# A change to a kernel

A Trainium2 kernel in raw Bass. Each change is traced through the code before it is run; then its result is given, and at the end why.

## The inputs

From the reference program:

~~~python
D_MODEL = 1024
BATCH = 1
SEQ = 256
DEPTH = 2
N_MIXERS = 2
N_META = 16
GDN_HEADS = 8
GDN_HEAD_DIM = 128
GDN_WIDTH = GDN_HEADS * GDN_HEAD_DIM
GDN_CONV = 4
CHUNK = 64
META_PAD = (-N_META) % CHUNK
SC_WIDTH = D_MODEL
SC_CONV = 3
D_FF = 2816
FFN_CONV = 3
N_LAYERS_A = (DEPTH + 1) // 2
N_LAYERS_B = DEPTH // 2
ALPHA = (2.0 * DEPTH) ** 0.25
BETA_INIT = (8.0 * DEPTH) ** -0.25
LN_EPS = 1e-5
RMS_EPS = 1e-6
L2_EPS = 1e-6
DEPTH_2 = 1
FOURIER_GROUPS = 4
FOURIER_WIDTH = D_MODEL // 2
FOURIER_GROUP_DIM = FOURIER_WIDTH // FOURIER_GROUPS
MLA_HEADS = 8
QK_NOPE_DIM = 64
QK_ROPE_DIM = 32
V_HEAD_DIM = (D_MODEL // 2) // MLA_HEADS
Q_LORA_RANK = 384
KV_LORA_RANK = 256
Q_BLOCK = 128
ROPE_THETA = 10000.0
NORM_EPS = 1e-6
N_ADA = 9
W_IN_COLS = FOURIER_WIDTH + Q_LORA_RANK + KV_LORA_RANK + QK_ROPE_DIM + 2 * D_MODEL
SPLIT_1 = FOURIER_WIDTH
SPLIT_2 = SPLIT_1 + Q_LORA_RANK
SPLIT_3 = SPLIT_2 + KV_LORA_RANK
SPLIT_4 = SPLIT_3 + QK_ROPE_DIM
_drawn_inputs = setup_inputs
def setup_inputs(seed=0):
    out = dict(first_inputs(seed))
    for name, value in second_inputs(seed + 1).items():
        if name != "x":
            out[name + "_2"] = value
    return out
def setup_inputs(seed=0):
    import zlib
    import numpy as np
    out = dict(_drawn_inputs(seed))
    spreads = {}
    factors = {'a_norm': 8.0,
     'ada_b_2': 4.644,
     'ffn1_norm_2': 8.0,
     'mix_norm_2': 8.0,
     'q_norm_2': 8.0,
     'w_q_up_2': 8.0,
     'kv_norm_2': 8.0,
     'w_kv_up_2': 4.573,
     'w_mla_out_2': 4.599,
     'ffn2_norm_2': 64.0,
     'final_norm_2': 8.847}
    for name, (base, spread) in spreads.items():
        noise = np.random.default_rng([zlib.crc32(name.encode()), seed]).standard_normal(out[name].shape)
        drawn = base * np.exp(spread * noise) if base else spread * noise
        out[name] = __import__('jax').numpy.asarray(drawn.astype(out[name].dtype))
    for name, factor in factors.items():
        out[name] = (out[name] * factor).astype(out[name].dtype)
    return out
~~~

## The kernel

This version passes the check below. Parts that the changes do not touch are left out, as marked.

~~~python
from contextlib import ExitStack
import numpy as np
import concourse.bass as bass
from concourse import mybir
F32 = mybir.dt.float32
F32R = mybir.dt.float32r
I32 = mybir.dt.int32
ALU = mybir.AluOpType
ACT = mybir.ActivationFunctionType
AX = mybir.AxisListType
P = 128
D = 1024
KT = D // P
SEQ = 256
META = 16
TOK = SEQ + META
D_FF = 2816
FT = D_FF // P
HEADS = 8
NBLK = 2 * HEADS + 1
MB = NBLK - 1
GROUPS = [(0, 4), (4, 4), (8, 4), (12, 4), (16, 1)]
ALPHA = (2.0 * 2) ** 0.25
LN_EPS, RMS_EPS, L2_EPS, NORM_EPS = 1e-5, 1e-6, 1e-6, 1e-6
SM_SCALE = 96 ** -0.5
PI_IN = float(np.nextafter(np.float32(np.pi), np.float32(0)))
TWO_PI = (6.28125, 0.0019350051879882812, 3.019916050e-7)
LEVELS = 7
N_A = 262
N_F0 = 260
N_B = 258
N_F1 = 256
SLOTS = 4
SLOT_BLOCKS = FT // 2
U_V, U_Z = 2 * KT, 3 * KT
U_FIRST, U_NEXT = (U_V, U_V + 1, U_V + 2), U_V + 3
class Phase:
    def __init__(self, name, first, units, blocks):
        self.name, self.first, self.units, self.blocks = name, first, units, blocks
def plan():
    first, out = 0, []
    for name, units, blocks in [
        ("a_in", 32, KT), ("a_out", 8, KT), ("up0", 2 * FT, KT), ("down0", 16, SLOT_BLOCKS),
        ("b_cx", 16, KT), ("b_gate", 8, KT), ("b_out", 8, KT), ("up1", 2 * FT, KT), ("down1", 16, SLOT_BLOCKS),
        ("up2", 2 * FT, KT), ("down2", 16, SLOT_BLOCKS), ("mix", 48, KT),
        ("up3", 2 * FT, KT), ("down3", 16, SLOT_BLOCKS),
    ]:
# ... lines 48 to 50 left out
PHASES = plan()
PH = {p.name: p for p in PHASES}
UNITS = PHASES[-1].first + PHASES[-1].units
BLOCKS_AFTER = {p.name: q.blocks for p, q in zip(PHASES, PHASES[1:])}
ADA_OPS = 9 * KT
ADA_AT = {"up0": 0, "down0": FT, "b_cx": FT + 16, "b_gate": FT + 24, "up1": FT + 28}
CONV_AT = {"up0": 0, "b_cx": FT, "up1": FT + KT}
GATE_AT = {"up0": 0, "up1": FT, "up2": 2 * FT, "up3": 3 * FT}
LATE_AT = {"up2": 0, "up3": FT}
Y_AT = {0: 0, 1: KT, 2: 2 * KT, 3: 3 * KT, 5: 4 * KT, 7: 5 * KT}
N_SH = SEQ + 2
HID_AT = {"up0": 0, "b_gate": FT, "up1": FT + KT, "up2": 2 * FT + KT, "up3": 3 * FT + KT}
SUMS_AT = {i: i * KT for i in range(8)}
X_LAT, X_UF, X_GA, X_Q, X_K, X_V, X_GB, X_GC, X_FO, X_MO, X_OUT = 1, 6, 10, 14, 17, 19, 20, 28, 32, 36, 40
RHS_AT = {"x": 0, "gdn": 8, "ln0": 16, "ln1": 24, "ln2": 32, "rms0": 40, "rms1": 48, "rms2": 56}
C_IDENT, C_MEAN, C_ONES, C_CAUSAL, C_CAUSAL_META, C_SAME_META, C_LEVEL = range(7)
C_PAIR = C_LEVEL
N_CONST = C_LEVEL + LEVELS
# ... lines 69 to 73 left out
V_ACONV = _place(24 * 4)
V_FCONV = _place(2 * FT * 3)
V_BCONV = _place(KT * 3)
V_LN = _place(8 * KT)
V_ANORM = _place(1)
V_ALOG = _place(NBLK)
V_DT = _place(NBLK)
V_HEAD = _place(HEADS)
V_C = _place(KT)
V_ADAB = _place(9 * KT)
V_NORM = _place(4 * KT)
V_QN = _place(3)
V_KVN = _place(2)
V_INVF = _place(1)
V_SIGN = _place(1)
N_VEC = _at
def build(nc, io):
    ctx = ExitStack()
    with ctx:
        sem = lambda name: ctx.enter_context(nc.semaphore(name))
# ... lines 94 to 104 left out
        hf = new("hf", [P, KT, TOK])
        xb_at = spot[0]
        xb = new("xb", [P, KT, TOK])
        hhi = new("hhi", [P, KT, TOK], F32R)
        hlo_at = spot[0]
        hlo = new("hlo", [P, KT, TOK], F32R)
        sqb = at("sqb", [P, KT, TOK], F32, hlo_at)
        arena = spot[0]
        ahi = new("ahi", [P, FT, N_F0], F32R)
        alo = new("alo", [P, FT, N_F0], F32R)
# ... lines 115 to 117 left out
        tb = new("tb", [P, 2, TOK])
        ab = new("ab", [P, 2, TOK])
        sb = new("sb", [P, 2, TOK])
        cm = new("cm", [P, N_CONST, P])
        vec = new("vec", [P, N_VEC])
        small = new("small", [P, 512])
# ... lines 124 to 171 left out
        ps = [ctx.enter_context(nc.psum_tensor(f"ps{i}", [P, 512], F32)) for i in range(8)]
# ... lines 173 to 175 left out
        unit_done = sem("unit_done")
        tiles_read = sem("tiles_read")
# ... lines 178 to 181 left out
        f_tap, f_conv, f_gate, hid_hi, hid_ready = sem("f_tap"), sem("f_conv"), sem("f_gate"), sem("hid_hi"), sem("hid_ready")
        mean_mm, xc_ready, sq_ready, var_mm, y_ready, hf_ready = (sem(n) for n in ("mean_mm", "xc_ready", "sq_ready", "var_mm", "y_ready", "hf_ready"))
        sum_ready, guess_ready, eps_ready = sem("sum_ready"), sem("guess_ready"), sem("eps_ready")
        dve_step, act_step = sem("dve_step"), sem("act_step")
        out_done = sem("out_done")
        sums = sb[:, 1, :]
        ident = cm[:, C_IDENT, :]
        ones = cm[:, C_ONES, :]
        def v1(i):
            return vec[:, i:i + 1] if isinstance(i, int) else vec[:, bass.ds(i, 1)]
# ... lines 192 to 207 left out
        def eps_of(eps):
            c = 316 + (eps == RMS_EPS)
            return small[:, c:c + 1]
        def ln_shift(i):
            return lambda m: col(V_LN + (2 * i + 1) * KT + m)
        def ln_gain(i):
            return lambda m: col(V_LN + 2 * i * KT + m)
# ... lines 215 to 225 left out
        def split_hi(act, t, s, blocks):
            if not blocks:
                return
            act.wait_ge(raw_loaded[s], t * 16 + 16)
            if not isinstance(t, int) or t:
                act.wait_ge(unit_done, t * SLOTS + (s + 1 - SLOTS))
            nc.scalar.activation(whi[:, s, 0:blocks * P], raw[:, s, 0:blocks * P], ACT.Copy).then_inc(hi_split, 1)
        def split_lo(dve, t, s, blocks):
            if not blocks:
                return
            dve.wait_ge(hi_split, t * SLOTS + (s + 1))
            nc.vector.tensor_tensor(wlo[:, s, 0:blocks * P], raw[:, s, 0:blocks * P],
                                    whi[:, s, 0:blocks * P], ALU.subtract).then_inc(lo_split, 1)
        def steps(eng, phase, body):
            t0, n = phase.first // SLOTS, phase.units // SLOTS
            after = BLOCKS_AFTER.get(phase.name, 0)
            whole = n if after == phase.blocks else n - 1
            with eng.Fori(0, whole) as i:
                body(i + t0, i, phase.blocks)
            if whole < n:
                body(n - 1 + t0, n - 1, after)
        def bcast(row, n):
            return row.unsqueeze(1).to_broadcast([P, n, row.shape[-1]])
# ... lines 249 to 255 left out
            def after(self, n=None):
                self.eng.wait_ge(self.s, self.n if n is None else n)
# ... lines 258 to 301 left out
        def _(act):
# ... lines 303 to 398 left out
            act.wait_ge(o_read, 5)
            nc.scalar.activation(ex[:], ot[:], ACT.Square).then_inc(sq_gdn, 1)
            a_z(U_Z + 6)
            a_z(U_Z + 7)
            for h in range(HEADS):
                act.wait_ge(og_ready, h + 1)
                nc.scalar.activation(hhi[:, h, 0:N_A], ogb[:, h, :], ACT.Copy).then_inc(rhs_hi, 1)
            def act_splits(phase):
                def body(t, i, blocks):
                    for s in range(SLOTS):
                        split_hi(act, t + 1, s, blocks)
                steps(act, phase, body)
            def act_hidden(name, n, taps=None):
                def body(t, i, blocks):
                    for p in range(2):
                        s0, s1 = 2 * p, 2 * p + 1
                        j = i * 2 + p
                        act.wait_ge(unit_done, t * SLOTS + (s0 + 1))
                        if taps is not None:
                            c = j + CONV_AT[name]
                            nc.scalar.activation(tb[:, p, 0:n], ps[s0][:, 0:n], ACT.Copy, scale=col(j * 3 + taps)).then_inc(f_tap, 1)
                            split_hi(act, t + 1, s0, blocks)
                            act.wait_ge(f_conv, c * 2 + 2)
                            nc.scalar.activation(sb[:, p, 0:n], tb[:, p, 0:n], ACT.Silu).then_inc(f_gate, 1)
                        else:
                            nc.scalar.activation(sb[:, p, 0:n], ps[s0][:, 0:n], ACT.Silu).then_inc(f_gate, 1)
                            split_hi(act, t + 1, s0, blocks)
                        split_hi(act, t + 1, s1, blocks)
                        act.wait_ge(tiles_read, t * SLOTS + (SLOTS + s0 + 2))
                        nc.scalar.activation(ahi[:, j, 0:n], ab[:, p, 0:n], ACT.Copy).then_inc(hid_hi, 1)
                steps(act, PH[name], body)
            def act_square(m, n, src):
                nc.scalar.activation(sqb[:, m, 0:n], src[:, m, 0:n], ACT.Square).then_inc(sq_ready, 1)
            def act_norm(i, n, eps, shift, version=None, src=None, ready=None):
                mine(nc.scalar.activation(small[:, 314:315], eps_of(eps), ACT.Abs_reciprocal_sqrt))
                if src is not None:
                    for m in range(KT):
                        ready(m)
                        act_square(m, n, src)
                act.wait_ge(var_mm, i + 1)
                nc.scalar.activation(ab[:, 0, 0:n], ps[5][:, 0:n], ACT.Abs_reciprocal_sqrt, bias=eps_of(eps)).then_inc(guess_ready, 1)
                if version:
                    for m in range(KT):
                        act.wait_ge(y_ready, Y_AT[i] + m + 1)
                        nc.scalar.activation(hhi[:, m, 0:n], xb[:, m, 0:n], ACT.Identity, bias=shift(m)).then_inc(rhs_hi, 1)
                if i < 4:
                    for m in range(KT):
                        act.wait_ge(y_ready, Y_AT[i] + m + 1)
                        nc.scalar.activation(hf[:, m, 0:n], xb[:, m, 0:n], ACT.Identity, bias=shift(m)).then_inc(hf_ready, 1)
            def act_ln(i, n, version=None):
                act_norm(i, n, LN_EPS, ln_shift(i), version, xb, lambda m: act.wait_ge(xc_ready, i * KT + m + 1))
            def act_late_norm(i, which, version, ready, squares, left):
                for m in range(KT):
                    ready(m)
                    if m == 0:
                        nc.scalar.activation(hhi[:, :, SEQ:N_SH], shifts(which), ACT.Copy)
                    nc.scalar.activation(hhi[:, m, 0:SEQ], hf[:, m, 0:SEQ], ACT.Copy, scale=a_of(which)(m)).then_inc(rhs_hi, 1)
                for m in left:
                    nc.scalar.activation(squares[:, m, 0:SEQ], hf[:, m, 0:SEQ], ACT.Square).then_inc(sq_ready, 1)
                mine(nc.scalar.activation(small[:, 314:315], eps_of(RMS_EPS), ACT.Abs_reciprocal_sqrt))
                act.wait_ge(var_mm, i + 1)
                nc.scalar.activation(ab[:, 0, 0:SEQ], ps[5][:, 0:SEQ], ACT.Abs_reciprocal_sqrt, bias=eps_of(RMS_EPS)).then_inc(guess_ready, 1)
            def act_hidden_late(name):
                def body(t, i, blocks):
                    for p in range(2):
                        s0, s1 = 2 * p, 2 * p + 1
                        j = i * 2 + p
                        split_hi(act, t + 1, s0, blocks)
                        act.wait_ge(late_g, j + (LATE_AT[name] + 1))
                        nc.scalar.activation(sb[:, p, 0:SEQ], tb[:, p, 0:SEQ], ACT.Silu, bias=small[:, 302 + p:303 + p]).then_inc(f_gate, 1)
                        split_hi(act, t + 1, s1, blocks)
                        act.wait_ge(tiles_read, t * SLOTS + (SLOTS + s0 + 2))
                        nc.scalar.activation(ahi[:, j, 0:SEQ], ab[:, p, 0:SEQ], ACT.Copy).then_inc(hid_hi, 1)
                steps(act, PH[name], body)
            def act_down_squares(name, i):
                def body(t, j, blocks):
                    for s in range(0, SLOTS, 2):
                        for k in range(2):
                            split_hi(act, t + 1, s + k, blocks)
                        m = j * 2 + s // 2
                        act.wait_ge(tiles_read, t * SLOTS + (SLOTS + s + 2))
                        nc.scalar.activation(sqb[:, m, 0:SEQ], hf[:, m, 0:SEQ], ACT.Square).then_inc(sq_ready, 1)
                steps(act, PH[name], body)
            act.wait_ge(eps_ready, 1)
            nc.scalar.activation(small[:, 300:308], vec[:, V_C:V_C + KT], ACT.Silu).then_inc(c_ready, 1)
            act_splits(PH["a_out"])
            act_ln(0, N_A, "ln0")
            act_hidden("up0", N_F0, V_FCONV)
            act_splits(PH["down0"])
            act_ln(1, N_F0, "ln1")
            def b_cx(t, i, blocks):
                for p in range(2):
                    act.wait_ge(unit_done, t * SLOTS + (2 * p + 1))
                    act.wait_ge(tiles_read, t * SLOTS + (2 * p + SLOTS))
                    nc.scalar.activation(tb[:, p, 0:N_F0], ps[2 * p][:, 0:N_F0], ACT.Copy).then_inc(f_tap, 1)
                    split_hi(act, t + 1, 2 * p, blocks)
                    split_hi(act, t + 1, 2 * p + 1, blocks)
            def b_gate(t, i, blocks):
                for s in range(SLOTS):
                    split_hi(act, t + 1, s, blocks)
                    act.wait_ge(tiles_read, t * SLOTS + (SLOTS + s + 1))
                    nc.scalar.activation(ahi[:, i * SLOTS + s, 0:N_B], ab[:, s % 2, 0:N_B], ACT.Copy).then_inc(hid_hi, 1)
            steps(act, PH["b_cx"], b_cx)
            steps(act, PH["b_gate"], b_gate)
            act_splits(PH["b_out"])
            act_ln(2, N_B, "ln2")
            act_hidden("up1", N_F1, V_FCONV + FT * 3)
            act_splits(PH["down1"])
            act_ln(3, N_F1)
            MIX = PH["mix"]
            M0 = MIX.first // SLOTS
# ... lines 510 to 620 left out
        def _(dve):
            mine = Steps(dve, dve_step)
            def step(instruction):
                mine(instruction)
                mine.after()
# ... lines 626 to 635 left out
            R = slice(64, 96)
# ... lines 637 to 819 left out
            for h in range(HEADS):
                rhs_rest("gdn", h, ogb[:, h, :], N_A)
            def dve_ada(o, r):
                dve.wait_ge(ld_ada[r], (o // 2) * 16 + 16)
                dve.wait_ge(ada_done, o + 1)
                a_ = acc[:, o // KT, :] if isinstance(o, int) else acc[:, bass.ds(o // KT, 1), :].rearrange("p a n -> p (a n)")
                nc.vector.scalar_tensor_tensor(a_, ring[:, r, :], small[:, bass.ds(o + 440, 1)], a_, ALU.mult, ALU.add).then_inc(ada_done, 1)
            def dve_residual(name, n, off):
                phase = PH[name]
                per = 2 if phase.blocks == SLOT_BLOCKS else 1
                def rest(t, i, s, blocks):
                    for j in range(per):
                        split_lo(dve, t + 1, s + j, blocks)
                def body(t, i, blocks, last=False):
                    for s in range(0, SLOTS, per):
                        m = i * (SLOTS // per) + s // per
                        dve.wait_ge(unit_done, t * SLOTS + (s + per))
                        nc.vector.scalar_tensor_tensor(xb[:, m, 0:n], hf[:, m, off:off + n], ALPHA, ps[s][:, 0:n],
                                                       ALU.mult, ALU.add).then_inc(tiles_read, per)
                        dve.wait_ge(tiles_read, t * SLOTS + (SLOTS + s + per))
                        nc.vector.tensor_tensor(sums[:, 0:n], sums[:, 0:n], xb[:, m, 0:n], ALU.add).then_inc(sum_ready, 1)
                        if not last or s < SLOTS - per:
                            rest(t, i, s, blocks)
                            if name in ADA_AT:
                                for j in range(2):
                                    dve_ada(i * 4 + (ADA_AT[name] + s + j), j)
                step(nc.vector.memset(sums[:, 0:n], 0.0))
                t0, k = phase.first // SLOTS, phase.units // SLOTS
                with dve.Fori(0, k - 1) as i:
                    body(i + t0, i, phase.blocks)
                body(k - 1 + t0, k - 1, BLOCKS_AFTER[name], last=True)
                return lambda: rest(k - 1 + t0, k - 1, SLOTS - per, BLOCKS_AFTER[name])
            def dve_hidden(name, n, taps=None):
                def body(t, i, blocks):
                    for p in range(2):
                        s0, s1 = 2 * p, 2 * p + 1
# ... lines 856 to 869 left out
                        if name in ADA_AT:
                            dve_ada(i * 2 + (ADA_AT[name] + p), p)
                        dve.wait_ge(hid_hi, j + (HID_AT[name] + 1))
                        nc.vector.tensor_tensor(alo[:, j, 0:n], ab[:, p, 0:n], ahi[:, j, 0:n], ALU.subtract).then_inc(hid_ready, 1)
                        split_lo(dve, t + 1, s1, blocks)
                steps(dve, PH[name], body)
            def dve_norm(i, n, src, eps, gain, shift, version=None, dst=None, meanwhile=None):
                if i < 4:
                    dve.wait_ge(mean_mm, i + 1)
                    for m in range(KT):
                        nc.vector.tensor_tensor(xb[:, m, 0:n], xb[:, m, 0:n], ps[4][:, 0:n], ALU.subtract).then_inc(xc_ready, 1)
                if meanwhile:
                    meanwhile()
                dve.wait_ge(guess_ready, i + 1)
                v_, y_, t_ = tb[:, 0, 0:n], ab[:, 0, 0:n], sb[:, 0, 0:n]
                step(nc.vector.tensor_tensor(t_, y_, y_, ALU.mult))
                step(nc.vector.scalar_tensor_tensor(v_, ps[5][:, 0:n], eps, t_, ALU.add, ALU.mult))
                step(nc.vector.scalar_tensor_tensor(y_, v_, 3.0, y_, ALU.subtract, ALU.mult))
                dst = xb if dst is None else dst
                for m in range(KT):
                    nc.vector.scalar_tensor_tensor(dst[:, m, 0:n], src[:, m, 0:n], gain(m), y_, ALU.mult, ALU.mult).then_inc(y_ready, 1)
                if version:
                    for m in range(KT):
                        dve.wait_ge(rhs_hi, RHS_AT[version] + m + 1)
                        nc.vector.scalar_tensor_tensor(hlo[:, m, 0:n], xb[:, m, 0:n], shift(m), hhi[:, m, 0:n],
                                                       ALU.add, ALU.subtract).then_inc(rhs_ready, 1)
            def dve_ln(i, n, version=None, meanwhile=None):
                dve_norm(i, n, xb, LN_EPS, ln_gain(i), ln_shift(i), version, meanwhile=meanwhile)
            for i in range(4):
                mine(nc.vector.tensor_scalar(vec[:, V_LN + 2 * i * KT:V_LN + (2 * i + 1) * KT], vec[:, V_LN + 2 * i * KT:V_LN + (2 * i + 1) * KT],
                                             -0.5, None, ALU.mult))
            mine(nc.vector.tensor_scalar(vec[:, V_NORM + 3 * KT:V_NORM + 4 * KT], vec[:, V_NORM + 3 * KT:V_NORM + 4 * KT], -0.5, None, ALU.mult))
            step(nc.vector.tensor_scalar(vec[:, V_QN:V_QN + 5], vec[:, V_QN:V_QN + 5], -0.5, None, ALU.mult))
            dve.wait_ge(c_ready, 1)
            step(nc.vector.tensor_copy(small[:, 440:512].rearrange("p (n k) -> p n k", k=KT), bcast(small[:, 300:308], 9)))
            rest_of_splits = dve_residual("a_out", N_A, TOK - N_A)
            dve_ln(0, N_A, "ln0", meanwhile=rest_of_splits)
            dve_hidden("up0", N_F0, V_FCONV)
            rest_of_splits = dve_residual("down0", N_F0, N_A - N_F0)
            dve_ln(1, N_F0, "ln1", meanwhile=rest_of_splits)
            for j in range(2):
                dve_ada(ADA_AT["b_cx"] - 2 + j, j)
# ... lines 912 to 929 left out
            def b_gate(t, i, blocks):
                for s in range(SLOTS):
# ... lines 932 to 935 left out
                    if s % 2:
                        dve_ada(i * 2 + (ADA_AT["b_gate"] + s // 2), s // 2)
                    dve.wait_ge(hid_hi, m + (HID_AT["b_gate"] + 1))
                    nc.vector.tensor_tensor(alo[:, m, 0:N_B], ab[:, s % 2, 0:N_B], ahi[:, m, 0:N_B], ALU.subtract).then_inc(hid_ready, 1)
            steps(dve, PH["b_cx"], b_cx)
            dve.wait_ge(tiles_read, SLOTS + PH["b_gate"].first)
            steps(dve, PH["b_gate"], b_gate)
            rest_of_splits = dve_residual("b_out", N_B, N_F0 - N_B)
            dve_ln(2, N_B, "ln2", meanwhile=rest_of_splits)
            dve_hidden("up1", N_F1, V_FCONV + FT * 3)
            rest_of_splits = dve_residual("down1", N_F1, N_B - N_F1)
            dve_ln(3, N_F1, meanwhile=rest_of_splits)
            MIX = PH["mix"]
            M0 = MIX.first // SLOTS
# ... lines 950 to 1120 left out
        def _(pe):
            def unit(t, s, blocks, n, rhi, rlo, out=None, first=True, last=True, k0=0, k_wait=None):
                pe.wait_ge(lo_split, t * SLOTS + (s + 1))
                if first:
                    pe.wait_ge(tiles_read, t * SLOTS + (s + 1))
                out = ps[s][:, 0:n] if out is None else out
                for k in range(blocks):
                    if k_wait is not None:
                        k_wait(k)
                    w = slice(k * P, (k + 1) * P)
                    nc.tensor.matmul(out, whi[:, s, w], rhi(k0 + k), start=first and k == 0, stop=False)
                    nc.tensor.matmul(out, whi[:, s, w], rlo(k0 + k), start=False, stop=False)
                    ins = nc.tensor.matmul(out, wlo[:, s, w], rhi(k0 + k), start=False, stop=last and k == blocks - 1)
                ins.then_inc(unit_done, 1)
            def first_step(t, n, version, norm=None):
                for s in range(2):
                    pe.wait_ge(lo_split, t * SLOTS + s + 1)
                    pe.wait_ge(tiles_read, t * SLOTS + s + 1)
                    for k in range(KT):
                        if s == 0:
                            pe.wait_ge(rhs_hi, RHS_AT[version] + k + 1)
                        w = slice(k * P, (k + 1) * P)
                        nc.tensor.matmul(ps[s][:, 0:n], whi[:, s, w], hhi[:, k, 0:n], start=k == 0, stop=False)
                        nc.tensor.matmul(ps[s][:, 0:n], wlo[:, s, w], hhi[:, k, 0:n], start=False, stop=False)
                for s in range(2):
                    for k in range(KT):
                        if s == 0:
                            pe.wait_ge(rhs_ready, RHS_AT[version] + k + 1)
                        ins = nc.tensor.matmul(ps[s][:, 0:n], whi[:, s, k * P:(k + 1) * P], hlo[:, k, 0:n], start=False, stop=k == KT - 1)
                    ins.then_inc(unit_done, 1)
                for s in range(2, SLOTS):
                    if s == {4: 3, 6: 2}.get(norm):
                        pe_norm(norm, SEQ)
                    unit(t, s, KT, n, lambda k: hhi[:, k, 0:n], lambda k: hlo[:, k, 0:n])
            def stream(phase, n, version=None, norm=None):
                t0 = phase.first // SLOTS
                if version:
                    first_step(t0, n, version, norm)
                with pe.Fori(t0 + (1 if version else 0), t0 + phase.units // SLOTS) as t:
                    for s in range(SLOTS):
                        unit(t, s, KT, n, lambda k: hhi[:, k, 0:n], lambda k: hlo[:, k, 0:n])
# ... lines 1162 to 1310 left out
            pe.wait_ge(cols_ready, 2)
            for g in (4, 0, 1, 2, 3):
                spread([1, 2, 3, 4, 0][g], *GROUPS[g], 12).then_inc(mm_gb, 1)
            def down(name, n):
                t0 = PH[name].first // SLOTS
                def wait_for(h0, upto):
                    def k_wait(k):
                        if h0 + k in upto:
                            pe.wait_ge(hid_ready, HID_AT[name.replace("down", "up")] + h0 + k + 1)
                    return k_wait
                with pe.Fori(t0, t0 + PH[name].units // SLOTS) as t:
                    for s in range(SLOTS):
                        h0 = SLOT_BLOCKS * (s % 2)
                        unit(t, s, SLOT_BLOCKS, n, lambda k: ahi[:, k, 0:n], lambda k: alo[:, k, 0:n], out=ps[s - s % 2][:, 0:n],
                             first=s % 2 == 0, last=s % 2 == 1, k0=h0,
                             k_wait=wait_for(h0, range(FT)) if s < 2 else None)
            def mods(*vectors):
                pe.wait_ge(ada_done, (vectors[-1] + 1) * KT + 1)
                for i in vectors:
                    for m in range(KT):
                        last = nc.tensor.matmul(ps[6][:, KT * i + m:KT * i + m + 1], acc[:, i, m * P:(m + 1) * P], ones[:, 0:1], start=True, stop=True)
                last.then_inc(mods_mm, 1)
            def pe_norm(i, n):
                if i < 4:
                    pe.wait_ge(sum_ready, SUMS_AT[i] + KT)
                    nc.tensor.matmul(ps[4][:, 0:n], cm[:, C_MEAN, :], sums[:, 0:n], start=True, stop=True).then_inc(mean_mm, 1)
                if i >= 4:
                    pe.wait_ge(sum_ready, SUMS_AT[i] + KT)
                    nc.tensor.matmul(ps[5][:, 0:n], cm[:, C_MEAN, :], sums[:, 0:n], start=True, stop=True).then_inc(var_mm, 1)
                    return
                for m in range(KT):
                    pe.wait_ge(sq_ready, i * KT + m + 1)
                    last = nc.tensor.matmul(ps[5][:, 0:n], cm[:, C_MEAN, :], sqb[:, m, 0:n], start=m == 0, stop=m == KT - 1)
                last.then_inc(var_mm, 1)
            stream(PH["a_out"], N_A, "gdn")
            pe_norm(0, N_A)
            stream(PH["up0"], N_A, "ln0")
            down("down0", N_F0)
            pe_norm(1, N_F0)
            mods(0, 1, 2)
            stream(PH["b_cx"], N_F0, "ln1")
            stream(PH["b_gate"], N_F0)
            t0 = PH["b_out"].first // SLOTS
            with pe.Fori(t0, t0 + 2) as t:
                for s in range(SLOTS):
                    unit(t, s, KT, N_B, lambda k: ahi[:, k, 0:N_B], lambda k: alo[:, k, 0:N_B],
                         k_wait=None if s else lambda k: pe.wait_ge(hid_ready, HID_AT["b_gate"] + k + 1))
            pe_norm(2, N_B)
            mods(3, 4, 5)
            stream(PH["up1"], N_B, "ln2")
            down("down1", N_F1)
            pe_norm(3, N_F1)
            mods(6, 7, 8)
            MIX = PH["mix"]
            M0 = MIX.first // SLOTS
# ... lines 1366 to 1369 left out
                def k_wait(k):
                    if version:
                        pe.wait_ge(rhs_ready, RHS_AT[version] + k + 1)
                    elif k % 2 == 0:
                        pe.wait_ge(y_lo, k // 2 + 1)
# ... lines 1375 to 1543 left out
    for at_, v_ in ((V_ALOG, a["a_log"][0]), (V_DT, a["a_dt_bias"][0])):
# ... lines 1545 to 1557 left out
def mixing_layout(a, f):
# ... lines 1559 to 1579 left out
    f["pos"] = np.tile(a["positions_2"].astype(np.int32), (32, 1))
# ... lines 1581 to 1588 left out
    f["vec"][64:96, V_INVF] = np.tile(inv.astype(np.float32), 2)
# ... lines 1590 to 1593 left out
def kernel(**inputs):
# ... lines 1595 to 1598 left out
    io = {n: nc.dram_tensor("in_" + n, v.shape, mybir.dt.from_np(v.dtype), kind="ExternalInput").ap() for n, v in arrays.items()}
    io["out"] = nc.dram_tensor("out", (P, KT, SEQ), F32, kind="ExternalOutput").ap()
# ... lines 1601 to 1605 left out
~~~

## The check

Each version is built for the chip and then run in the instruction-level simulator with its race detector on. The run must end, and the outputs must be finite and agree with the reference within bounds. A version can fail by a data race, a semaphore race, a deadlock, NaN or inf, wrong values, a read of memory that it has not written, or a refusal by the build. The simulator fills memory that was never written with NaN and refuses most reads of bytes that still belong to an earlier tile. The race detector takes semaphore waits and drains, with what follows from them, as order. Queue order serves between TensorE's matmuls and transposes, except in the row-tile case below; on another engine it does not order a compute instruction's write after an earlier compute instruction's read, whatever the distance. It also counts as data races, when nothing orders them, two engines on one PSUM bank and 32-partition quadrant, reads included; two matmuls from different row tiles of one tiling mode into one bank and quadrant; and two Pool instructions in which different Q7 cores both read or both write the same 16 partitions, the cores being counted from each operand's start partition. A wait on an engine's compute instruction covers its earlier compute instructions. Most reads of SBUF or PSUM bytes last written under another tensor's name are refused, padding included.

## Change 1, to the kernel above

~~~diff
--- before.py
+++ after.py
@@ -60,7 +60,10 @@
 Y_AT = {0: 0, 1: KT, 2: 2 * KT, 3: 3 * KT, 5: 4 * KT, 7: 5 * KT}
 N_SH = SEQ + 2
 HID_AT = {"up0": 0, "b_gate": FT, "up1": FT + KT, "up2": 2 * FT + KT, "up3": 3 * FT + KT}
-SUMS_AT = {i: i * KT for i in range(8)}
+SUMS_AT = {i: (KT - 1) * min(i, 4) + KT * max(i - 4, 0) for i in range(8)}
+LN_PHASES = ("a_out", "down0", "b_out", "down1")
+RAW_TILES = {"a_out": 3, "down0": 2, "b_out": 3, "down1": 2}
+SHIFT_TILES = 2
 X_LAT, X_UF, X_GA, X_Q, X_K, X_V, X_GB, X_GC, X_FO, X_MO, X_OUT = 1, 6, 10, 14, 17, 19, 20, 28, 32, 36, 40
 RHS_AT = {"x": 0, "gdn": 8, "ln0": 16, "ln1": 24, "ln2": 32, "rms0": 40, "rms1": 48, "rms2": 56}
 C_IDENT, C_MEAN, C_ONES, C_CAUSAL, C_CAUSAL_META, C_SAME_META, C_LEVEL = range(7)
@@ -185,6 +188,7 @@
         dve_step, act_step = sem("dve_step"), sem("act_step")
         out_done = sem("out_done")
         sums = sb[:, 1, :]
+        v_ready, sq_sum = sem("v_ready"), sem("sq_sum")
         ident = cm[:, C_IDENT, :]
         ones = cm[:, C_ONES, :]
         def v1(i):
@@ -403,11 +407,6 @@
             for h in range(HEADS):
                 act.wait_ge(og_ready, h + 1)
                 nc.scalar.activation(hhi[:, h, 0:N_A], ogb[:, h, :], ACT.Copy).then_inc(rhs_hi, 1)
-            def act_splits(phase):
-                def body(t, i, blocks):
-                    for s in range(SLOTS):
-                        split_hi(act, t + 1, s, blocks)
-                steps(act, phase, body)
             def act_hidden(name, n, taps=None):
                 def body(t, i, blocks):
                     for p in range(2):
@@ -427,16 +426,34 @@
                         act.wait_ge(tiles_read, t * SLOTS + (SLOTS + s0 + 2))
                         nc.scalar.activation(ahi[:, j, 0:n], ab[:, p, 0:n], ACT.Copy).then_inc(hid_hi, 1)
                 steps(act, PH[name], body)
-            def act_square(m, n, src):
-                nc.scalar.activation(sqb[:, m, 0:n], src[:, m, 0:n], ACT.Square).then_inc(sq_ready, 1)
-            def act_norm(i, n, eps, shift, version=None, src=None, ready=None):
-                mine(nc.scalar.activation(small[:, 314:315], eps_of(eps), ACT.Abs_reciprocal_sqrt))
-                if src is not None:
-                    for m in range(KT):
-                        ready(m)
-                        act_square(m, n, src)
-                act.wait_ge(var_mm, i + 1)
-                nc.scalar.activation(ab[:, 0, 0:n], ps[5][:, 0:n], ACT.Abs_reciprocal_sqrt, bias=eps_of(eps)).then_inc(guess_ready, 1)
+            def act_before_ln(i, name, n):
+                phase = PH[name]
+                per = 2 if phase.blocks == SLOT_BLOCKS else 1
+                t0, k, after = phase.first // SLOTS, phase.units // SLOTS, BLOCKS_AFTER[name]
+                mine(nc.scalar.activation(small[:, 314:315], eps_of(LN_EPS), ACT.Abs_reciprocal_sqrt))
+                def square(m):
+                    act.wait_ge(xc_ready, i * KT + m + 1)
+                    if m >= 2:
+                        act.wait_ge(sq_sum, i * (KT - 1) + max(2, m - 1))
+                    nc.scalar.activation(ab[:, m % 2, 0:n], xb[:, m, 0:n], ACT.Square).then_inc(sq_ready, 1)
+                done = 0
+                for u in range(phase.units):
+                    if u == phase.units - 1:
+                        square(KT - 1)
+                    split_hi(act, t0 + u // SLOTS + 1, u % SLOTS, phase.blocks if u // SLOTS < k - 1 else after)
+                    tiles = (u + 1) // per
+                    if u % per == per - 1 and tiles > RAW_TILES[name] and tiles < KT:
+                        while done < tiles:
+                            square(done)
+                            done += 1
+            def act_norm(i, n, eps, shift, version=None):
+                if i < 4:
+                    act.wait_ge(v_ready, i + 1)
+                    nc.scalar.activation(ab[:, 0, 0:n], tb[:, 0, 0:n], ACT.Abs_reciprocal_sqrt).then_inc(guess_ready, 1)
+                else:
+                    mine(nc.scalar.activation(small[:, 314:315], eps_of(eps), ACT.Abs_reciprocal_sqrt))
+                    act.wait_ge(var_mm, i + 1)
+                    nc.scalar.activation(ab[:, 0, 0:n], ps[5][:, 0:n], ACT.Abs_reciprocal_sqrt, bias=eps_of(eps)).then_inc(guess_ready, 1)
                 if version:
                     for m in range(KT):
                         act.wait_ge(y_ready, Y_AT[i] + m + 1)
@@ -446,7 +463,7 @@
                         act.wait_ge(y_ready, Y_AT[i] + m + 1)
                         nc.scalar.activation(hf[:, m, 0:n], xb[:, m, 0:n], ACT.Identity, bias=shift(m)).then_inc(hf_ready, 1)
             def act_ln(i, n, version=None):
-                act_norm(i, n, LN_EPS, ln_shift(i), version, xb, lambda m: act.wait_ge(xc_ready, i * KT + m + 1))
+                act_norm(i, n, LN_EPS, ln_shift(i), version)
             def act_late_norm(i, which, version, ready, squares, left):
                 for m in range(KT):
                     ready(m)
@@ -481,10 +498,10 @@
                 steps(act, PH[name], body)
             act.wait_ge(eps_ready, 1)
             nc.scalar.activation(small[:, 300:308], vec[:, V_C:V_C + KT], ACT.Silu).then_inc(c_ready, 1)
-            act_splits(PH["a_out"])
+            act_before_ln(0, "a_out", N_A)
             act_ln(0, N_A, "ln0")
             act_hidden("up0", N_F0, V_FCONV)
-            act_splits(PH["down0"])
+            act_before_ln(1, "down0", N_F0)
             act_ln(1, N_F0, "ln1")
             def b_cx(t, i, blocks):
                 for p in range(2):
@@ -500,10 +517,10 @@
                     nc.scalar.activation(ahi[:, i * SLOTS + s, 0:N_B], ab[:, s % 2, 0:N_B], ACT.Copy).then_inc(hid_hi, 1)
             steps(act, PH["b_cx"], b_cx)
             steps(act, PH["b_gate"], b_gate)
-            act_splits(PH["b_out"])
+            act_before_ln(2, "b_out", N_B)
             act_ln(2, N_B, "ln2")
             act_hidden("up1", N_F1, V_FCONV + FT * 3)
-            act_splits(PH["down1"])
+            act_before_ln(3, "down1", N_F1)
             act_ln(3, N_F1)
             MIX = PH["mix"]
             M0 = MIX.first // SLOTS
@@ -824,31 +841,67 @@
                 dve.wait_ge(ada_done, o + 1)
                 a_ = acc[:, o // KT, :] if isinstance(o, int) else acc[:, bass.ds(o // KT, 1), :].rearrange("p a n -> p (a n)")
                 nc.vector.scalar_tensor_tensor(a_, ring[:, r, :], small[:, bass.ds(o + 440, 1)], a_, ALU.mult, ALU.add).then_inc(ada_done, 1)
-            def dve_residual(name, n, off):
+            def dve_residual(norm, name, n, off):
                 phase = PH[name]
                 per = 2 if phase.blocks == SLOT_BLOCKS else 1
-                def rest(t, i, s, blocks):
-                    for j in range(per):
-                        split_lo(dve, t + 1, s + j, blocks)
-                def body(t, i, blocks, last=False):
-                    for s in range(0, SLOTS, per):
-                        m = i * (SLOTS // per) + s // per
-                        dve.wait_ge(unit_done, t * SLOTS + (s + per))
-                        nc.vector.scalar_tensor_tensor(xb[:, m, 0:n], hf[:, m, off:off + n], ALPHA, ps[s][:, 0:n],
-                                                       ALU.mult, ALU.add).then_inc(tiles_read, per)
-                        dve.wait_ge(tiles_read, t * SLOTS + (SLOTS + s + per))
-                        nc.vector.tensor_tensor(sums[:, 0:n], sums[:, 0:n], xb[:, m, 0:n], ALU.add).then_inc(sum_ready, 1)
-                        if not last or s < SLOTS - per:
-                            rest(t, i, s, blocks)
-                            if name in ADA_AT:
-                                for j in range(2):
-                                    dve_ada(i * 4 + (ADA_AT[name] + s + j), j)
-                step(nc.vector.memset(sums[:, 0:n], 0.0))
-                t0, k = phase.first // SLOTS, phase.units // SLOTS
-                with dve.Fori(0, k - 1) as i:
-                    body(i + t0, i, phase.blocks)
-                body(k - 1 + t0, k - 1, BLOCKS_AFTER[name], last=True)
-                return lambda: rest(k - 1 + t0, k - 1, SLOTS - per, BLOCKS_AFTER[name])
+                t0, k, after, raw_tiles = phase.first // SLOTS, phase.units // SLOTS, BLOCKS_AFTER[name], RAW_TILES[name]
+                shift, squares = tb[:, 0, 0:n], sb[:, 0, 0:n]
+                x_of = lambda m: xb[:, m, 0:n]
+                h_of = lambda m: hf[:, m, off:off + n]
+                def lo_of(u):
+                    split_lo(dve, t0 + u // SLOTS + 1, u % SLOTS, phase.blocks if u // SLOTS < k - 1 else after)
+                def sum_up(m):
+                    if m == 0:
+                        return
+                    dve.wait_ge(tiles_read, SLOTS + phase.first + (m + 1) * per)
+                    if m > 1:
+                        dve.wait_ge(sum_ready, SUMS_AT[norm] + m)
+                    nc.vector.tensor_tensor(sums[:, 0:n], x_of(0) if m == 1 else sums[:, 0:n], x_of(m), ALU.add).then_inc(sum_ready, 2 if m == 1 else 1)
+                def square_up(m):
+                    dve.wait_ge(sq_ready, norm * KT + m + 1)
+                    if m > 1:
+                        dve.wait_ge(sq_sum, norm * (KT - 1) + m)
+                    if m:
+                        nc.vector.tensor_tensor(squares, ab[:, 0, 0:n] if m == 1 else squares, ab[:, m % 2, 0:n], ALU.add).then_inc(sq_sum, 2 if m == 1 else 1)
+                def centre_residual(m):
+                    step(nc.vector.scalar_tensor_tensor(h_of(m), h_of(m), ALPHA, shift, ALU.mult, ALU.subtract))
+                squared = 0
+                for m in range(KT):
+                    u = (m + 1) * per - 1
+                    if m == KT - 1 and per == 2:
+                        lo_of(u - 1)
+                    dve.wait_ge(unit_done, phase.first + u + 1)
+                    bank = ps[(u - per + 1) % SLOTS][:, 0:n]
+                    if m < raw_tiles:
+                        nc.vector.scalar_tensor_tensor(x_of(m), h_of(m), ALPHA, bank, ALU.mult, ALU.add).then_inc(tiles_read, per)
+                        sum_up(m)
+                        if m == raw_tiles - 1:
+                            dve.wait_ge(mean_mm, 2 * norm + 1)
+                            step(nc.vector.tensor_scalar(shift, ps[4][:, 0:n], KT / SHIFT_TILES, None, ALU.mult))
+                            for j in range(raw_tiles):
+                                if j == raw_tiles - 1:
+                                    dve.wait_ge(sum_ready, SUMS_AT[norm] + raw_tiles)
+                                nc.vector.tensor_tensor(x_of(j), x_of(j), shift, ALU.subtract).then_inc(xc_ready, 1)
+                            centre_residual(m + 1)
+                    else:
+                        nc.vector.tensor_tensor(x_of(m), h_of(m), bank, ALU.add).then_inc(xc_ready, 1)
+                        if m == KT - 1:
+                            break
+                        nc.vector.memset(small[:, 310:311], 0.0).then_inc(tiles_read, per)
+                        sum_up(m)
+                        centre_residual(m + 1)
+                    for j in range(u - per + 1, u + 1):
+                        lo_of(j)
+                        if name in ADA_AT:
+                            dve_ada(ADA_AT[name] + j, j % 2)
+                    while m >= raw_tiles and squared <= m:
+                        square_up(squared)
+                        squared += 1
+                nc.vector.memset(small[:, 310:311], 0.0).then_inc(tiles_read, per)
+                for j in range(per):
+                    if name in ADA_AT:
+                        dve_ada(ADA_AT[name] + phase.units - per + j, j)
+                return lambda: lo_of(phase.units - 1)
             def dve_hidden(name, n, taps=None):
                 def body(t, i, blocks):
                     for p in range(2):
@@ -874,25 +927,39 @@
                         split_lo(dve, t + 1, s1, blocks)
                 steps(dve, PH[name], body)
             def dve_norm(i, n, src, eps, gain, shift, version=None, dst=None, meanwhile=None):
+                v_, y_, t_ = tb[:, 0, 0:n], ab[:, 0, 0:n], sb[:, 0, 0:n]
+                dst = xb if dst is None else dst
+                ahead = 3
+                def take_rest(m):
+                    mine(nc.vector.tensor_tensor(xb[:, m, 0:n], xb[:, m, 0:n], tb[:, 1, 0:n], ALU.subtract))
                 if i < 4:
-                    dve.wait_ge(mean_mm, i + 1)
-                    for m in range(KT):
-                        nc.vector.tensor_tensor(xb[:, m, 0:n], xb[:, m, 0:n], ps[4][:, 0:n], ALU.subtract).then_inc(xc_ready, 1)
-                if meanwhile:
-                    meanwhile()
+                    rest, rest2 = tb[:, 1, 0:n], sb[:, 1, 0:n]
+                    dve.wait_ge(mean_mm, 2 * i + 2)
+                    step(nc.vector.scalar_tensor_tensor(rest, v_, -RAW_TILES[LN_PHASES[i]] / KT, ps[4][:, 0:n], ALU.mult, ALU.add))
+                    step(nc.vector.tensor_tensor(rest2, rest, rest, ALU.mult))
+                    dve.wait_ge(var_mm, i + 1)
+                    nc.vector.scalar_tensor_tensor(v_, ps[5][:, 0:n], eps, rest2, ALU.add, ALU.subtract).then_inc(v_ready, 1)
+                    for m in range(ahead):
+                        take_rest(m)
                 dve.wait_ge(guess_ready, i + 1)
-                v_, y_, t_ = tb[:, 0, 0:n], ab[:, 0, 0:n], sb[:, 0, 0:n]
                 step(nc.vector.tensor_tensor(t_, y_, y_, ALU.mult))
-                step(nc.vector.scalar_tensor_tensor(v_, ps[5][:, 0:n], eps, t_, ALU.add, ALU.mult))
+                if i < 4:
+                    step(nc.vector.tensor_tensor(v_, v_, t_, ALU.mult))
+                else:
+                    step(nc.vector.scalar_tensor_tensor(v_, ps[5][:, 0:n], eps, t_, ALU.add, ALU.mult))
                 step(nc.vector.scalar_tensor_tensor(y_, v_, 3.0, y_, ALU.subtract, ALU.mult))
-                dst = xb if dst is None else dst
                 for m in range(KT):
+                    if i < 4 and m >= ahead:
+                        take_rest(m)
+                        mine.after()
                     nc.vector.scalar_tensor_tensor(dst[:, m, 0:n], src[:, m, 0:n], gain(m), y_, ALU.mult, ALU.mult).then_inc(y_ready, 1)
                 if version:
                     for m in range(KT):
                         dve.wait_ge(rhs_hi, RHS_AT[version] + m + 1)
                         nc.vector.scalar_tensor_tensor(hlo[:, m, 0:n], xb[:, m, 0:n], shift(m), hhi[:, m, 0:n],
                                                        ALU.add, ALU.subtract).then_inc(rhs_ready, 1)
+                if meanwhile:
+                    meanwhile()
             def dve_ln(i, n, version=None, meanwhile=None):
                 dve_norm(i, n, xb, LN_EPS, ln_gain(i), ln_shift(i), version, meanwhile=meanwhile)
             for i in range(4):
@@ -902,10 +969,10 @@
             step(nc.vector.tensor_scalar(vec[:, V_QN:V_QN + 5], vec[:, V_QN:V_QN + 5], -0.5, None, ALU.mult))
             dve.wait_ge(c_ready, 1)
             step(nc.vector.tensor_copy(small[:, 440:512].rearrange("p (n k) -> p n k", k=KT), bcast(small[:, 300:308], 9)))
-            rest_of_splits = dve_residual("a_out", N_A, TOK - N_A)
+            rest_of_splits = dve_residual(0, "a_out", N_A, TOK - N_A)
             dve_ln(0, N_A, "ln0", meanwhile=rest_of_splits)
             dve_hidden("up0", N_F0, V_FCONV)
-            rest_of_splits = dve_residual("down0", N_F0, N_A - N_F0)
+            rest_of_splits = dve_residual(1, "down0", N_F0, N_A - N_F0)
             dve_ln(1, N_F0, "ln1", meanwhile=rest_of_splits)
             for j in range(2):
                 dve_ada(ADA_AT["b_cx"] - 2 + j, j)
@@ -940,10 +1007,10 @@
             steps(dve, PH["b_cx"], b_cx)
             dve.wait_ge(tiles_read, SLOTS + PH["b_gate"].first)
             steps(dve, PH["b_gate"], b_gate)
-            rest_of_splits = dve_residual("b_out", N_B, N_F0 - N_B)
+            rest_of_splits = dve_residual(2, "b_out", N_B, N_F0 - N_B)
             dve_ln(2, N_B, "ln2", meanwhile=rest_of_splits)
             dve_hidden("up1", N_F1, V_FCONV + FT * 3)
-            rest_of_splits = dve_residual("down1", N_F1, N_B - N_F1)
+            rest_of_splits = dve_residual(3, "down1", N_F1, N_B - N_F1)
             dve_ln(3, N_F1, meanwhile=rest_of_splits)
             MIX = PH["mix"]
             M0 = MIX.first // SLOTS
@@ -1132,7 +1199,7 @@
                     nc.tensor.matmul(out, whi[:, s, w], rlo(k0 + k), start=False, stop=False)
                     ins = nc.tensor.matmul(out, wlo[:, s, w], rhi(k0 + k), start=False, stop=last and k == blocks - 1)
                 ins.then_inc(unit_done, 1)
-            def first_step(t, n, version, norm=None):
+            def first_step(t, n, version, norm=None, until=SLOTS):
                 for s in range(2):
                     pe.wait_ge(lo_split, t * SLOTS + s + 1)
                     pe.wait_ge(tiles_read, t * SLOTS + s + 1)
@@ -1148,7 +1215,7 @@
                             pe.wait_ge(rhs_ready, RHS_AT[version] + k + 1)
                         ins = nc.tensor.matmul(ps[s][:, 0:n], whi[:, s, k * P:(k + 1) * P], hlo[:, k, 0:n], start=False, stop=k == KT - 1)
                     ins.then_inc(unit_done, 1)
-                for s in range(2, SLOTS):
+                for s in range(2, until):
                     if s == {4: 3, 6: 2}.get(norm):
                         pe_norm(norm, SEQ)
                     unit(t, s, KT, n, lambda k: hhi[:, k, 0:n], lambda k: hlo[:, k, 0:n])
@@ -1311,19 +1378,31 @@
             pe.wait_ge(cols_ready, 2)
             for g in (4, 0, 1, 2, 3):
                 spread([1, 2, 3, 4, 0][g], *GROUPS[g], 12).then_inc(mm_gb, 1)
-            def down(name, n):
+            def down(name, n, norm=None):
                 t0 = PH[name].first // SLOTS
                 def wait_for(h0, upto):
                     def k_wait(k):
                         if h0 + k in upto:
                             pe.wait_ge(hid_ready, HID_AT[name.replace("down", "up")] + h0 + k + 1)
                     return k_wait
-                with pe.Fori(t0, t0 + PH[name].units // SLOTS) as t:
-                    for s in range(SLOTS):
-                        h0 = SLOT_BLOCKS * (s % 2)
-                        unit(t, s, SLOT_BLOCKS, n, lambda k: ahi[:, k, 0:n], lambda k: alo[:, k, 0:n], out=ps[s - s % 2][:, 0:n],
-                             first=s % 2 == 0, last=s % 2 == 1, k0=h0,
-                             k_wait=wait_for(h0, range(FT)) if s < 2 else None)
+                def half(t, s):
+                    h0 = SLOT_BLOCKS * (s % 2)
+                    unit(t, s, SLOT_BLOCKS, n, lambda k: ahi[:, k, 0:n], lambda k: alo[:, k, 0:n], out=ps[s - s % 2][:, 0:n],
+                         first=s % 2 == 0, last=s % 2 == 1, k0=h0,
+                         k_wait=wait_for(h0, range(FT)) if s < 2 else None)
+                if norm is None:
+                    with pe.Fori(t0, t0 + PH[name].units // SLOTS) as t:
+                        for s in range(SLOTS):
+                            half(t, s)
+                    return
+                for u in range(PH[name].units):
+                    half(t0 + u // SLOTS, u % SLOTS)
+                    if u == SLOTS:
+                        shift_mm(norm, n)
+                    if u == PH[name].units - 2:
+                        sums_mm(norm, n)
+                        squares_mm(norm, n)
+                last_tile_mm(norm, n)
             def mods(*vectors):
                 pe.wait_ge(ada_done, (vectors[-1] + 1) * KT + 1)
                 for i in vectors:
@@ -1331,35 +1410,54 @@
                         last = nc.tensor.matmul(ps[6][:, KT * i + m:KT * i + m + 1], acc[:, i, m * P:(m + 1) * P], ones[:, 0:1], start=True, stop=True)
                 last.then_inc(mods_mm, 1)
             def pe_norm(i, n):
-                if i < 4:
-                    pe.wait_ge(sum_ready, SUMS_AT[i] + KT)
-                    nc.tensor.matmul(ps[4][:, 0:n], cm[:, C_MEAN, :], sums[:, 0:n], start=True, stop=True).then_inc(mean_mm, 1)
-                if i >= 4:
-                    pe.wait_ge(sum_ready, SUMS_AT[i] + KT)
-                    nc.tensor.matmul(ps[5][:, 0:n], cm[:, C_MEAN, :], sums[:, 0:n], start=True, stop=True).then_inc(var_mm, 1)
-                    return
-                for m in range(KT):
-                    pe.wait_ge(sq_ready, i * KT + m + 1)
-                    last = nc.tensor.matmul(ps[5][:, 0:n], cm[:, C_MEAN, :], sqb[:, m, 0:n], start=m == 0, stop=m == KT - 1)
-                last.then_inc(var_mm, 1)
-            stream(PH["a_out"], N_A, "gdn")
-            pe_norm(0, N_A)
+                pe.wait_ge(sum_ready, SUMS_AT[i] + KT)
+                nc.tensor.matmul(ps[5][:, 0:n], cm[:, C_MEAN, :], sums[:, 0:n], start=True, stop=True).then_inc(var_mm, 1)
+            mean = cm[:, C_MEAN, :]
+            def shift_mm(i, n):
+                pe.wait_ge(sum_ready, SUMS_AT[i] + SHIFT_TILES)
+                nc.tensor.matmul(ps[4][:, 0:n], mean, sums[:, 0:n], start=True, stop=True).then_inc(mean_mm, 1)
+            def sums_mm(i, n):
+                pe.wait_ge(xc_ready, i * KT + 1)
+                pe.wait_ge(sum_ready, SUMS_AT[i] + KT - 1)
+                nc.tensor.matmul(ps[4][:, 0:n], mean, sums[:, 0:n], start=True, stop=False)
+            def squares_mm(i, n):
+                pe.wait_ge(sq_sum, (i + 1) * (KT - 1))
+                nc.tensor.matmul(ps[5][:, 0:n], mean, sb[:, 0, 0:n], start=True, stop=False)
+            def last_tile_mm(i, n):
+                pe.wait_ge(xc_ready, i * KT + KT)
+                nc.tensor.matmul(ps[4][:, 0:n], mean, xb[:, KT - 1, 0:n], start=False, stop=True).then_inc(mean_mm, 1)
+                pe.wait_ge(sq_ready, i * KT + KT)
+                nc.tensor.matmul(ps[5][:, 0:n], mean, ab[:, (KT - 1) % 2, 0:n], start=False, stop=True).then_inc(var_mm, 1)
+            t0 = PH["a_out"].first // SLOTS
+            first_step(t0, N_A, "gdn", until=SLOTS - 1)
+            shift_mm(0, N_A)
+            for u in range(SLOTS - 1, 2 * SLOTS):
+                unit(t0 + u // SLOTS, u % SLOTS, KT, N_A, lambda k: hhi[:, k, 0:N_A], lambda k: hlo[:, k, 0:N_A],
+                     k_wait=(lambda k: sums_mm(0, N_A) if k == KT - 1 else None) if u == 2 * SLOTS - 1 else None)
+            squares_mm(0, N_A)
+            last_tile_mm(0, N_A)
             stream(PH["up0"], N_A, "ln0")
-            down("down0", N_F0)
-            pe_norm(1, N_F0)
+            down("down0", N_F0, norm=1)
             mods(0, 1, 2)
             stream(PH["b_cx"], N_F0, "ln1")
             stream(PH["b_gate"], N_F0)
             t0 = PH["b_out"].first // SLOTS
-            with pe.Fori(t0, t0 + 2) as t:
-                for s in range(SLOTS):
-                    unit(t, s, KT, N_B, lambda k: ahi[:, k, 0:N_B], lambda k: alo[:, k, 0:N_B],
-                         k_wait=None if s else lambda k: pe.wait_ge(hid_ready, HID_AT["b_gate"] + k + 1))
-            pe_norm(2, N_B)
+            def b_out_k(u):
+                def k_wait(k):
+                    if u == 0:
+                        pe.wait_ge(hid_ready, HID_AT["b_gate"] + k + 1)
+                    if u == 2 * SLOTS - 1 and k == KT - 1:
+                        sums_mm(2, N_B)
+                return k_wait
+            for u in range(2 * SLOTS):
+                unit(t0 + u // SLOTS, u % SLOTS, KT, N_B, lambda k: ahi[:, k, 0:N_B], lambda k: alo[:, k, 0:N_B], k_wait=b_out_k(u))
+                if u == 2:
+                    shift_mm(2, N_B)
+            squares_mm(2, N_B)
+            last_tile_mm(2, N_B)
             mods(3, 4, 5)
             stream(PH["up1"], N_B, "ln2")
-            down("down1", N_F1)
-            pe_norm(3, N_F1)
+            down("down1", N_F1, norm=3)
             mods(6, 7, 8)
             MIX = PH["mix"]
             M0 = MIX.first // SLOTS
~~~

### Trace

1. Hunks in order.
 - `SUMS_AT` becomes 7 per norm for i<4, then 8 per norm: 0, 7, 14, 21, 28, 36. `RAW_TILES` is 3/2/3/2 and `SHIFT_TILES` is 2.
 - New semaphores `v_ready` and `sq_sum`.
 - ACT: `act_splits` goes; `act_before_ln` interleaves `split_hi` with squares into `ab[:, m % 2]`. `act_norm` takes `tb[:, 0]` as input for i<4.
 - DVE: `dve_residual` is unrolled. Besides what `split_lo` and `dve_ada` touch, it touches `xb`, `hf`, `ab`, `sums` (`sb` slot 1), `squares` (`sb` slot 0), `shift` (`tb` slot 0), `small` column 310, and banks 0 to 4.
 - `dve_norm` uses `tb` slot 1 and `sb` slot 1 as scratch and moves `meanwhile` last.
 - PE: `first_step` gets `until`; `down` is unrolled with a norm; new `shift_mm`, `sums_mm`, `squares_mm`, `last_tile_mm` on banks 4 and 5.

2. `sum_ready` counts. `sum_up(0)` returns, m=1 adds 2, m=2 to 6 add 1 each, and m=7 breaks before the call. The total is 7, so after four norms it is 28, equal to `SUMS_AT[4]`. `sum_up(2)` waits for base+2, which m=1 has supplied. `sums_mm` waits for base+7. These counts agree.

3. `mean_mm` counts. `shift_mm` gives one and `last_tile_mm` another, while the middle `sums_mm` gives none. DVE waits for `2 * norm + 1` and later `2 * i + 2`, which agrees.

4. Could `a_out` deadlock at the shift? PE runs units 0, 1, 2 in `first_step(..., until=SLOTS - 1)`, then `shift_mm(0)`. DVE at m=2 waits for `unit_done` first+3, forms `xb[2]`, calls `sum_up(2)`, then waits for `mean_mm` 1. PE needs `sum_ready` 2, given at m=1 after unit 1. Nothing waits in a circle. For `down0`, `shift_mm` comes after unit 4, whose `lo_split` and `tiles_read` come from DVE's m=0 pass: `lo_of(0)` and two increments above the base of 4. DVE at m=1 holds on `mean_mm` meanwhile. No deadlock there either.

5. Who may overwrite `sums` while `shift_mm` reads it? The PE lines are `pe.wait_ge(sum_ready, SUMS_AT[i] + SHIFT_TILES)` and a matmul with `sums[:, 0:n]` as its moving operand. At value 2 the buffer holds x0+x1.
 - Norm 1 (`down0`, raw 2): at m=1 DVE does `sum_up(1)`, then `dve.wait_ge(mean_mm, 2 * norm + 1)`. The next write, `sum_up(2)`, is at m=2, after that wait. Closed.
 - Norm 0 (`a_out`, raw 3): m=0 writes x0. m=1 writes x1 and `sums`, bringing `sum_ready` to 2. At m=2, u=2, DVE waits for `unit_done` first+3, writes x2, and runs `sum_up(2)`. This waits for `tiles_read` SLOTS+first+3, which DVE's own residual supplies, and for `sum_ready` 2, also DVE's own. It then writes `sums` in place. Only afterwards does the branch `if m == raw_tiles - 1:` wait for `mean_mm`.
 
 The PE side of that trip is unit 2, whose last matmul makes `unit_done` first+3, followed by `shift_mm`. The signal DVE waited for therefore precedes the shift matmul in PE order. It covers PE's earlier instructions, not the following one. `sum_ready` runs DVE to PE and orders the matmul only after the m=1 write.

6. Does another wait supply the missing edge? `xc_ready` is incremented later by DVE. `tiles_read` is incremented by DVE. The `unit_done` wait at m=2 is three units, so unit 3, which would lie after `shift_mm`, is not required. No `mean_mm` wait stands before the `sum_up(2)` line. Thus DVE's write of `sb[:, 1, 0:262]` and PE's read of the same bytes have no order. The Trainium skill's overview states that engines run in parallel and synchronize only through semaphores, and that unsynced concurrent access to one memory is a hazard.

7. Would it also spoil values? If x2 were included, the shift would be a different number per column, still equal on all partitions because the mean matrix spreads it. `rest` is formed as the total mean minus shift·3/8, so the algebra takes any uniform shift. The visible effect is thus a race, with values probably near the reference.

8. Norm 2 (`b_out`, raw 3) has the same shape: `if u == 2: shift_mm(2, N_B)` after unit 2, and DVE's m=2 waits for that same unit. The fault recurs.

9. Raw tiles' centring: does `x_of(j) - shift` overwrite `xb[0]` before `sum_up(1)` has read it? `mean_mm` follows PE's wait for `sum_ready` base+2, so `sum_up(1)` is covered. The last raw tile has its own `sum_ready` wait of base+`raw_tiles`, 3 or 2. Closed.

10. Squares, norm 0: at u=3 ACT has `tiles` 4 > 3 and squares 0 to 3. `square(2)` waits for `sq_sum` 2, which `square_up(1)` gives after reading both `ab` slots. `square(3)` also needs 2, and `square(4)` needs 3, given by the slot-0 read at m=2. `lo_of(3)` needs the `split_hi` of u=3, issued before the squares. The last `square(7)` waits for 6, and DVE's m=6 pass reaches 7. Closed.

11. Bank 4: `sums_mm` overwrites it after `xc_ready` i*KT+1, and the first such increment comes after the `step` that read the bank into `shift`. Banks 0 to 3 are released by the `memset` carrying `tiles_read`, behind a DVE read; a wait on that engine covers earlier instructions. Bank 5's final matmul waits for `sq_ready` i*KT+8.

12. Left-out lines of `mix` and `dve_hidden` do not decide the above. The unordered pair of step 5 arises in the first norm, on every schedule, with no wait to close it. No earlier refusal, NaN or deadlock was found. The forecast is a data race on `sums`, between `shift_mm(0)` and `sum_up(2)`.

Verdict before the run: it fails with a data race (chance of passing: 6 in 100).

### Result

The version failed with a data race.

~~~text
RaceCondition: Single-core race (core 0)
WRITE(sb_63) without proper synchronization with prior op READ(sb_63) which is PE instruction #1406, but this WRITE is only synchronized with PE instructions through #1405.
Prior Instruction I-7162 :  PE Matmult wait:S[sum_ready]>=2 out=[dt.float32@ps4_set:[[512, 128], [1, 262]]] in=[dt.float32@sb_63_set+272:[[544, 128], [1, 262]], dt.float32@cm_64_set+128:[[1664, 128], [1, 128]]] start_tensor_calc=True stop_tensor_calc=True tile_size=(128, 128) tile_position=(0, 0)  update:S[mean_mm]++1
Current Instruction I-3552 : DVE TensorTensor wait:S[sum_ready]>=2 out=[dt.float32@sb_63_set+272:[[544, 128], [1, 262]]] in=[dt.float32@sb_63_set+272:[[544, 128], [1, 262]], dt.float32@xb_53_set+544:[[2176, 128], [1, 262]]] op=AluOpType.add  update:S[sum_ready]++1
~~~

## Trying a fix

Step 5 found it: PE #1406 (`mean_mm`) reads `sb_63`, which `sum_up(2)` overwrites, synchronized only through #1405; norm 2 repeats it. A `mean_mm` wait must precede that write. Separately, `dve_residual`'s tail and the unchanged loop after `dve_ln(1)` both run `dve_ada` for 36 and 37.

~~~diff
--- before.py
+++ after.py
@@ -857,4 +857,6 @@
                     if m > 1:
                         dve.wait_ge(sum_ready, SUMS_AT[norm] + m)
+                    if m == SHIFT_TILES:
+                        dve.wait_ge(mean_mm, 2 * norm + 1)
                     nc.vector.tensor_tensor(sums[:, 0:n], x_of(0) if m == 1 else sums[:, 0:n], x_of(m), ALU.add).then_inc(sum_ready, 2 if m == 1 else 1)
                 def square_up(m):
@@ -899,7 +901,4 @@
                         squared += 1
                 nc.vector.memset(small[:, 310:311], 0.0).then_inc(tiles_read, per)
-                for j in range(per):
-                    if name in ADA_AT:
-                        dve_ada(ADA_AT[name] + phase.units - per + j, j)
                 return lambda: lo_of(phase.units - 1)
             def dve_hidden(name, n, taps=None):
~~~

The wait puts every third write of `sums` after `shift_mm`, which needs only `sum_ready` base+2, so no circle forms. Removing the tail keeps `ada_done` at one increment per block, avoids adding two blocks twice, and leaves the passing version's late placement. The interleaved `lo_of`/`dve_ada` order against the left-out loader, and other left-out users of the scratch tiles, remain the risk; the printed counts otherwise agree. Chance of passing: 81 in 100.

The patched version passed the check.

The run confirms that the patched version passes in the simulator (it was not run on a chip). The `mean_mm` wait cures the race and adds no surplus order; the later wait in norms 0 and 2 becomes redundant. It gives up the overlap of `sum_up(2)` with `shift_mm`. No run tested the deleted tail alone. The forecast's "every third write of `sums`" is false: `sum_up(2)` makes the second write.

## Why change 1 failed

The rule is the check's, that semaphore waits make order; the Trainium skill's overview agrees that engines synchronize only through semaphores. Before the change these lines were protected because the one matmul on `sums` waited for all eight additions of the norm.

The second fault, read from the code, breaks a rule of the kernel's own counts: each `dve_ada` operation adds into `acc` in place and raises `ada_done` once, so it has to be issued exactly once.

On a chip the overlap is real, but a disturbed shift is still uniform over partitions and `rest` corrects for it, so harm from this pair is unclear (not run).

The trace in hindsight. Step 5 decided the case and holds, with step 6 closing the other waits. Step 11 is only incomplete: for the raw tiles the residual `scalar_tensor_tensor` itself carries `tiles_read`, and the `memset` does so for the later tiles.

The trace missed the second fault, the two `dve_ada` operations FT+14 and FT+15 issued twice. The patched version deletes the tail that repeated them.

Step 8's repeat in norm 2 is cured by the same wait, since `sum_up` serves norms 0 to 3. Step 12's remark on left-out lines rests on what is not printed.

To carry over. When a running sum gains a mid-way reader on another engine, check that the next in-place addition is ordered after that reader, by a signal of the reader or of a later compute instruction or drain of its engine, waited for directly or through a chain of waits. A wait on the instruction before the reader does not cover it.
